# A change to a kernel

A Trainium2 kernel in raw Bass. Each change is traced through the code before it is run; then its result is given, and at the end why.

## The inputs

From the reference program:

~~~python
D_MODEL = 1024
BATCH = 1
SEQ = 512
DEPTH = 1
MEM_TOKENS = 256
D_FF = 2816
NORM_EPS = 1e-6
GDN_HEADS = 4
GDN_HEAD_DIM = 128
GDN_WIDTH = GDN_HEADS * GDN_HEAD_DIM
GDN_CONV = 4
GDN_CHUNK = 64
MOBA_HEADS = 4
MOBA_HEAD_DIM = 64
MOBA_WIDTH = MOBA_HEADS * MOBA_HEAD_DIM
MOBA_BLOCK = 256
MOBA_TOPK = 3
MOBA_Q_BLOCK = 128
MEM_HEADS = 4
MEM_HEAD_DIM = 64
MEM_WIDTH = MEM_HEADS * MEM_HEAD_DIM
D_MIX = GDN_WIDTH + MOBA_WIDTH + MEM_WIDTH
IN_SPLITS = (GDN_WIDTH, GDN_WIDTH, GDN_WIDTH, GDN_WIDTH, GDN_HEADS, GDN_HEADS,
             MOBA_WIDTH, MOBA_WIDTH, MOBA_WIDTH, MEM_WIDTH)
kernel_name = "hymba_gdn_moba_macaron_layer"
_drawn_inputs = setup_inputs
def setup_inputs(seed: int = 0) -> dict:
    key = jax.random.key(seed)
    ks = jax.random.split(key, 24)
    f32 = jnp.float32
    L = DEPTH
    d_in = sum(IN_SPLITS)
    def dense(k, fan_in, fan_out):
        return jax.random.normal(k, (L, fan_in, fan_out), f32) * fan_in ** -0.5
    def gain(k, n):
        return 1.0 + 0.02 * jax.random.normal(k, (L, n), f32)
    dt = jnp.exp(jax.random.uniform(ks[8], (L, GDN_HEADS), f32, math.log(1e-3), math.log(1e-1)))
    return {
        "x": jax.random.normal(ks[0], (BATCH, SEQ, D_MODEL), f32),
        "mem": jax.random.normal(ks[1], (BATCH, MEM_TOKENS, D_MODEL), f32),
        "ffn1_norm": gain(ks[2], D_MODEL),
        "ffn1_w_gate": dense(ks[3], D_MODEL, D_FF),
        "ffn1_w_up": dense(ks[4], D_MODEL, D_FF),
        "ffn1_w_down": dense(ks[5], D_FF, D_MODEL),
        "mix_norm": gain(ks[6], D_MODEL),
        "w_in": dense(ks[7], D_MODEL, d_in),
        "gdn_conv_w": jax.random.normal(ks[9], (L, GDN_CONV, 3 * GDN_WIDTH), f32) * GDN_CONV ** -0.5,
        "gdn_a_log": jnp.log(jax.random.uniform(ks[10], (L, GDN_HEADS), f32, 1.0, 16.0)),
        "gdn_dt_bias": dt + jnp.log(-jnp.expm1(-dt)),
        "gdn_out_norm": gain(ks[11], GDN_HEAD_DIM),
        "moba_q_norm": gain(ks[12], MOBA_HEAD_DIM),
        "moba_k_norm": gain(ks[13], MOBA_HEAD_DIM),
        "mem_norm": gain(ks[14], D_MODEL),
        "w_mem_kv": dense(ks[15], D_MODEL, 2 * MEM_WIDTH),
        "mem_q_norm": gain(ks[16], MEM_HEAD_DIM),
        "mem_k_norm": gain(ks[17], MEM_HEAD_DIM),
        "w_out": dense(ks[18], D_MIX, D_MODEL),
        "ffn2_norm": gain(ks[19], D_MODEL),
        "ffn2_w_gate": dense(ks[20], D_MODEL, D_FF),
        "ffn2_w_up": dense(ks[21], D_MODEL, D_FF),
        "ffn2_w_down": dense(ks[22], D_FF, D_MODEL),
    }
def setup_inputs(seed=0):
    import zlib
    import numpy as np
    out = dict(_drawn_inputs(seed))
    spreads = {}
    factors = {'ffn1_norm': 5.773,
     'mix_norm': 4.022,
     'gdn_out_norm': 20.352,
     'moba_q_norm': 196.241,
     'moba_k_norm': 144.86,
     'mem_norm': 32.981,
     'mem_q_norm': 27.458,
     'mem_k_norm': 33.616,
     'ffn2_norm': 34.517}
    for name, (base, spread) in spreads.items():
        noise = np.random.default_rng([zlib.crc32(name.encode()), seed]).standard_normal(out[name].shape)
        drawn = base * np.exp(spread * noise) if base else spread * noise
        out[name] = __import__('jax').numpy.asarray(drawn.astype(out[name].dtype))
    for name, factor in factors.items():
        out[name] = (out[name] * factor).astype(out[name].dtype)
    return out
~~~

## The kernel

This version passes the check below. Parts that the changes do not touch are left out, as marked.

~~~python
from contextlib import ExitStack
import concourse.bass as bass
from concourse import mybir
F32 = mybir.dt.float32
F32R = mybir.dt.float32r
ALU = mybir.AluOpType
ACT = mybir.ActivationFunctionType
AX = mybir.AxisListType
P = 128
T = 512
NC_ = T // P
D = 1024
KD = D // P
M = 256
MC = M // P
FG = 2816 // 256
# ... lines 17 to 26 left out
PAIR = 512
# ... lines 28 to 34 left out
RING = 3
EARLY = 4
HALF = T // 2
K2 = KD // 2
PIECE = 512
SLOTS = RING * 4
CLASSIC = 3
FAST = FG - CLASSIC
BODY = 18
POOLED = 14
USED = BODY * FAST + 3
LAST_DOWN = BODY * FAST + 4
# ... lines 47 to 62 left out
def build(nc, stream, fast_stream, x_in, mem_in, ab_in, small_in, const_in, out):
    with ExitStack() as ctx:
# ... lines 65 to 76 left out
        def operand(name, at):
            hi, _, low_at = place(f"{name}_hi", [P, K2, HALF], F32R, at=at)
            lo, _, _ = place(f"{name}_lo", [P, K2, HALF], F32R, at=low_at)
            total, _, _ = place(f"{name}_sum", [P, K2, HALF], at=low_at)
# ... lines 81 to 83 left out
        x, _, _ = place("x", [P, KD, T])
        ahi, a_hi0, _ = place("ahi", [P, KD, T], F32R)
        alo, a_lo0, _ = place("alo", [P, KD, T], F32R)
        raw, _, _ = place("raw", [P, RAW, 2048])
        whi, whi_at, _ = place("whi", [P, RING, 2048], F32R)
        wlo, wlo_at, _ = place("wlo", [P, RING, 2048], F32R)
        rbc, _, _ = place("rbc", [P, T])
        cst, _, _ = place("cst", [P, C_N])
        small, _, _ = place("small", [P, S_N])
        rtm, _, _ = place("rtm", [P, 3, NC_])
        rmem, _, _ = place("rmem", [P, 2, MC])
        msq_, _, _ = place("stat_mean", [P, 48])
        root, _, _ = place("stat_root", [P, 48])
        newt, _, _ = place("stat_newton", [P, 48])
        inv0, _, _ = place("stat_inv", [P, 48])
        rqk, _, _ = place("rqk", [P, 8, NC_])
        ratt, _, _ = place("ratt", [P, 6, NC_, 2])
        rmk, _, _ = place("rmk", [P, MC, H])
        gain_qk, _, _ = place("gain_qk", [P, 2])
        gates, _, _ = place("gates", [P, 16, 16])
        picks, _, _ = place("picks", [P, 4], F32R)
        columns_, columns_at, _ = place("columns", [P, P])
        column_parts, _, _ = place("column_parts", [P, 2, 16], F32R, at=columns_at)
        rowmax, _, _ = place("rowmax", [P, 4])
        negmax, _, _ = place("negmax", [P, 4])
        rowsum, _, _ = place("rowsum", [P, 4])
        rowinv, _, _ = place("rowinv", [P, 4])
        cursor[0] = (cursor[0] + 255) // 256 * 256
        mid = cursor[0]
        qkv, _, _ = place("qkv", [P, 12, T])
        z, z_at, _ = place("z", [P, H, T])
        mq, _, _ = place("mq", [P, 2, T])
        mk, _, _ = place("mk", [P, 2, T])
        cq, cq_at, _ = place("cq", [P, 2, T])
        mv, _, _ = place("mv", [P, NC_, M])
        ck, _, _ = place("ck", [P, 2, M])
        cv, _, _ = place("cv", [P, MC, M])
        kt, kt_at, _ = place("kt", [P, NC_, H, P])
        pt, pt_at, _ = place("pt", [P, NC_, H, P])
        xt, xt_at, _ = place("xt", [P, NC_, H, P])
        dec, dec_at, _ = place("dec", [P, H, P])
        at_, at_at, _ = place("at", [P, 2, H, P])
        abr, _, _ = place("abr", [P, MV], at=dec_at)
        abhi, _, nxt = place("abhi", [P, MV], F32R, at=at_at)
        ablo, _, _ = place("ablo", [P, MV], F32R, at=nxt)
        _, spare, _ = place("spare", [P, T])
        top = cursor[0]
        assert top <= base + arena_bytes - 600, (top, base + arena_bytes)
        cin, _, nxt = place("cin", [P, 2, T + 4], at=kt_at)
        sqk, _, _ = place("sqk", [P, 4, T], at=xt_at)
        sqa, _, _ = place("sqa", [P, 4, T], at=z_at)
        blocks_, _, _ = place("blocks", [P, 2 * H, P], F32R, at=xt_at)
        blocks = blocks_[:, :, DH:P]
        pairs_pick, _, _ = place("pairs_pick", [P, 4, DH], F32R, at=z_at + 3 * T * 4)
# ... lines 138 to 145 left out
        mem_ptr, _, _ = place("mem_ptr", [P, 2, MC, P], at=xt_at + two)
# ... lines 147 to 149 left out
        rsb, _, nxt = place("rsb", [P, H, P], at=a_lo0)
        vsb, _, nxt = place("vsb", [P, H, P], at=nxt)
        state, _, _ = place("state", [P, 2, H, P], at=nxt)
        gbuf, _, nxt = place("gbuf", [P, 2, T], at=mid)
        raw_gate, _, _ = place("raw_gate", [P, 2048], at=nxt)
        hhi, _, nxt = place("hhi", [P, 4, T], F32R, at=nxt)
        hlo, _, nxt2 = place("hlo", [P, 4, T], F32R, at=nxt)
        sqx, _, _ = place("sqx", [P, KD, T], at=z_at)
        memx, _, nxt = place("memx", [P, KD, M], at=kt_at)
        memhi, _, nxt = place("memhi", [P, KD, M], F32R, at=nxt)
        memlo, _, nxt = place("memlo", [P, KD, M], F32R, at=nxt)
        memsq, _, _ = place("memsq", [P, KD, M], at=cq_at)
        warm, _, _ = place("warm", [P, T], F32R, at=mid)
        msum, _, _ = place("msum", [P, M], at=at_at + 3 * M * 4)
        p6_at = nxt2
        mksq, _, nxt2 = place("mksq", [P, 2, M], at=nxt2)
        ck_rows, _, _ = place("ck_rows", [P, MC, M], at=spare)
        assert nxt2 <= z_at
        ahi2, _, _ = place("ahi2", [P, KD, T], F32R, at=kt_at)
        alo2, _, _ = place("alo2", [P, KD, T], F32R, at=z_at)
        sqx2, _, nxt2 = place("sqx2", [P, KD, T], at=mid + 2 * T * 4)
# ... lines 171 to 173 left out
        p6, _, nxt2 = place("p6", [P, 2, HALF], at=p6_at)
        u2, _, nxt2 = place("u2", [P, 2, HALF], at=nxt2)
# ... lines 176 to 185 left out
        psum = [ctx.enter_context(nc.psum_tensor(f"bank{i}", [P, T], F32)) for i in range(8)]
# ... lines 187 to 200 left out
        def product(q, r):
# ... lines 202 to 210 left out
        def places(pos, n):
            while n:
                at = (PIECE // 128 + pos) % SLOTS
                m = min(n, SLOTS - at)
                yield at * PIECE, m * PIECE
                pos, n = pos + m, n - m
# ... lines 217 to 220 left out
        def in_ring(parts, at, n):
            return parts[:].rearrange("p s n -> p (s n)")[:, at:at + n]
# ... lines 223 to 246 left out
        cst_in, tables_in, small_sem, out_done = (sem(n) for n in ("cst_in", "tables_in", "small_sem", "out_done"))
        gate_out = sem("gate_out")
# ... lines 249 to 252 left out
        piece_hi, piece_lo = sem("piece_hi"), sem("piece_lo")
# ... lines 254 to 259 left out
        s_ready, f_hi, f_lo, f_down_lo, f_used = (
            sem(n) for n in ("s_ready", "f_hi", "f_lo", "f_down_lo", "f_used"))
# ... lines 262 to 272 left out
        a_hi, a_lo, sq_ready, stat_done = sem("a_hi"), sem("a_lo"), sem("sq_ready"), sem("stat_done")
        rtm_ready, rbc_ps, r_ready = sem("rtm_ready"), sem("rbc_ps"), sem("r_ready")
        gate_done, gate_scaled, silu_done, up_done = (
            sem(n) for n in ("gate_done", "gate_scaled", "silu_done", "up_done"))
        silu_scaled, h_done, h_hi, h_lo = sem("silu_scaled"), sem("h_done"), sem("h_hi"), sem("h_lo")
        down_done, x_added = sem("down_done"), sem("x_added")
# ... lines 279 to 306 left out
        def wslice(parts, u, k, c0, n, width):
            s = u % RING
            return parts[:, s, k * width + c0:k * width + c0 + n]
# ... lines 310 to 316 left out
        STAT_BANKS = [(6, 7), (4, 5), (4, 5)]
        R_BANKS = [7, 5]
# ... lines 319 to 321 left out
        SCORE_BANKS, TURN_BANKS = (2, 3), (7, 0)
        SCAN_BANK, O_BANKS, STAT_BANK = 1, (0, 0, 4, 4), 6
        def first_piece(i):
            k0, k1, u = PIECES[i], PIECES[i + 1], PIECES[i] // 4
            c0 = PAIR * (k0 - 4 * u)
# ... lines 327 to 336 left out
        def _(sp):
            def part(u, c0, c1, done):
                sp.dma_start(raw_unit(u)[:, c0:c1], stream[u:u + 1, :, c0:c1].rearrange("o p n -> (o p) n")
                             ).then_inc(done, 16)
            def unit(u):
                sp.dma_start(raw_unit(u), stream[u:u + 1, :, :].rearrange("o p n -> (o p) n")
                             ).then_inc(raw_in[u % RAW], 16)
            sp.dma_start(small[:], small_in).then_inc(small_sem, 16)
            for i in range(NP):
                k0, k1 = PIECES[i], PIECES[i + 1]
                u, c0, c1, n = first_piece(i)
                part(u, c0, c1, raw_in[u] if i in ENDS else w0_in[n])
                sp.dma_start(x[:, k0:k1, :], x_in[:, k0:k1, :]).then_inc(x_sem[i], 16)
            for i in range(2):
                sp.dma_start(memx[:, 4 * i:4 * i + 4, :], mem_in[:, 4 * i:4 * i + 4, :]).then_inc(mem_sems[i], 16)
            sp.wait_ge(w_lo, 1)
            part(2, 0, 1024, half_in[0])
            part(2, 1024, 2048, raw_in[0])
            sp.dma_start(cst[:, 0:C_LEV], const_in[:, 0:C_LEV]).then_inc(cst_in, 16)
            sp.dma_start(cst[:, C_SEL:C_N], const_in[:, C_SEL:C_N]).then_inc(cst_in, 16)
            sp.wait_ge(w_lo, 2)
            part(3, 0, 1024, half_in[1])
            part(3, 1024, 2048, raw_in[1])
            sp.wait_ge(w_hi, U_MEM + 1)
            unit(EARLY)
            sp.dma_start(abr[:], ab_in).then_inc(tables_in, 16)
            sp.dma_start(cst[:, C_LEV:C_SEL], const_in[:, C_LEV:C_SEL]).then_inc(tables_in, 16)
# ... lines 364 to 367 left out
            def ffn_units(f):
                for i in range(FAST):
                    for g in range(2):
                        if i == 0:
                            sp.wait_ge(w_lo, U_SECOND[f] + 5 + g)
                        else:
                            sp.wait_ge(f_lo, POOLED * (FAST * f + i - 1) + (11, 14)[g])
                        fast(f, i, g)
                    if i > 0:
                        sp.wait_ge(f_down_lo, (FAST + 1) * f + i)
                    elif f == 0:
                        sp.wait_ge(t_lo, 5)
                        sp.wait_ge(t_sum, 4)
                    fast(f, i, 2)
                sp.wait_ge(f_down_lo, (FAST + 1) * f + FAST)
                n = (3 * FAST + 1) * f + 3 * FAST
                sp.dma_start(raw_of(f, 2), fast_stream[n:n + 1, :, :].rearrange("o p n -> (o p) n")
                             ).then_inc(fast_in[2], 16)
            for u in range(EARLY + 1, U_IN):
                sp.wait_ge(w_lo, u + 1 - RAW)
                unit(u)
            ffn_units(0)
            for u in range(U_IN, UNITS):
                if u < U_IN + RAW:
                    sp.wait_ge(f_lo, POOLED * (FAST - 1) + (11, 14)[u % RAW])
                else:
# ... lines 394 to 403 stand in the diff
                pool.wait_ge(w_hi, u + 1)
                parts = 2 if U_SECOND[0] <= u < U_IN or u >= U_FFN[1] else 1
                for c0 in range(0, 2048, 2048 // parts):
                    c1 = c0 + 2048 // parts
                    ins = nc.gpsimd.tensor_tensor(wlo[:, u % RING, c0:c1], raw_unit(u)[:, c0:c1],
                                                  whi[:, u % RING, c0:c1].bitcast(F32), ALU.subtract)
# ... lines 410 to 412 left out
            def piece_low(f, i, q):
# ... lines 414 to 417 left out
                pos = piece_at(i, q)
                pool.wait_ge(f_hi, (BODY * FAST + 4) * f + pos + 1)
                for ring_at, n in places(pos, 1):
                    nc.gpsimd.tensor_tensor(in_ring(wlo, ring_at, n), whole[:, PIECE * at:PIECE * (at + 1)],
                                            in_ring(whi, ring_at, n).bitcast(F32), ALU.subtract).then_inc(f_lo, 1)
# ... lines 423 to 454 left out
            for u in range(U_IN, U_IN + 11):
                if u == U_IN:
                    pool.wait_ge(h_lo, 2 * FG)
# ... lines 458 to 477 left out
        def _(act):
            A = nc.scalar
            def weight_hi(u):
                act.wait_ge(raw_in[u % RAW], u // RAW * 16 + 16)
                if u == U_IN:
                    act.wait_ge(f_used, BODY * (FAST - 1) + 11)
# ... lines 484 to 487 left out
                A.activation(whi[:, u % RING, :], raw_unit(u), ACT.Copy).then_inc(w_hi, 1)
            def sqrt(n, width, c0=0):
                act.wait_ge(mean_ready, n + 1)
                A.activation(root[:, c0:c0 + width], msq_[:, c0:c0 + width], ACT.Sqrt).then_inc(root_ready, 1)
# ... lines 492 to 501 left out
            def part_hi(u, c0, c1, landed, count, done):
                act.wait_ge(landed, count)
                A.activation(whi[:, u % RING, c0:c1], raw_unit(u)[:, c0:c1], ACT.Copy).then_inc(done, 1)
            def x_high(stage, gain, d):
                A.activation(x_hi[stage][:, d, :], x[:, d, :], ACT.Copy, scale=col(gain + d)).then_inc(a_hi, 1)
            def x_square(stage, d):
                A.activation(x_sq[stage][:, d, :], x[:, d, :], ACT.Square).then_inc(sq_ready, 1)
            for i in range(NP):
                u, c0, c1, n = first_piece(i)
# ... lines 511 to 526 left out
            for i in range(2):
# ... lines 528 to 532 left out
                part_hi(2 + i, 0, 1024, half_in[i], 16, piece_hi)
                part_hi(2 + i, 1024, 2048, raw_in[i], 32, w_hi)
            for a in range(2):
                act.wait_ge(gate_done, a + 1)
                A.activation(gbuf[:, a, :], psum[a][:], ACT.Copy).then_inc(gate_out, 1)
# ... lines 538 to 541 left out
            wide_root(0, 0)
            act.wait_ge(ck_ps, 2)
            for c in range(MC):
                A.activation(ck_rows[:, c, :], psum[4 + c][:, 0:M], ACT.Copy).then_inc(ck_raw, 1)
                A.activation(mksq[:, c, :], psum[4 + c][:, 0:M], ACT.Square).then_inc(ck_sq, 1)
# ... lines 547 to 553 stand in the diff
                    if f == 0 and unit == 0 and a == 0:
                        act.wait_ge(w_lo, EARLY + 1)
                    A.activation(hhi[:, 2 * (unit % 2) + a, :], gbuf[:, a, :], ACT.Copy).then_inc(h_hi, 1)
            def t_high(f, j):
                if j == T_B11:
                    act.wait_ge(xn_ready, KD * f + K2)
                elif j in (T_1, T_3, T_2):
                    act.wait_ge(t_sum, 4 * f + j)
                elif j == T_4:
# ... lines 563 to 567 left out
            def pieces_high(f, i, q, n):
                pos = down_at(i) if q == 14 else piece_at(i, q)
                if i == FAST:
                    pos = LAST_DOWN
# ... lines 572 to 586 left out
                elif last < SLOTS:
                    act.wait_ge(f_used, USED * f + 1)
                else:
                    act.wait_ge(f_used, USED * f + last - SLOTS + 2)
                whole = raw_of(f, g) if src == "raw" else sums[f][g][:]
                c0 = PIECE * at
                for ring_at, m in places(pos, n):
                    A.activation(in_ring(whi, ring_at, m), whole[:, c0:c0 + m], ACT.Copy).then_inc(f_hi, m // PIECE)
                    c0 += m
            def p6_copy(f, i, g):
                n = 2 * (FAST * f + i) + g
                act.wait_ge(four_done, n + 1)
                A.activation(p6[:, g, :], psum[2 * g][:, HALF:T], ACT.Copy).then_inc(p6_sb, 1)
            def fast_silu(f, i, e):
                if e == 0:
                    act.wait_ge(x_bank_done, 2 * (FAST * f + i) + 1)
                    act.wait_ge(h_lo, 2 * FG * f + 2 * (i + CLASSIC))
                else:
                    act.wait_ge(y_fixed, 2 * (FAST * f + i) + 1)
                A.activation(gbuf[:, e, :], psum[e][:], ACT.Silu).then_inc(silu_done, 1)
            def fast_hidden_high(f, i):
                for e in range(2):
                    act.wait_ge(h_done, 2 * FG * f + 2 * (i + CLASSIC) + e + 1)
                    A.activation(quarters(hhi, (i + CLASSIC) % 2, e), two(e), ACT.Copy).then_inc(h_hi, 1)
# ... lines 611 to 692 left out
            x_parts(1, S_GM, lambda d: act.wait_ge(x_added, KD * (FG - 1) + d + 1))
            weight_hi(U_IN + 1)
            for n in range(6):
# ... lines 696 to 701 left out
                for q in (2 * n, 2 * n + 1):
                    act.wait_ge(conv_done, q + 1)
                    A.activation(qkv[:, q, :], psum[CONV_BANKS[q % 2]][:], ACT.Silu).then_inc(qkv_ready, 1)
# ... lines 705 to 784 left out
            def result(p):
                c, t = divmod(p, 2)
                act.wait_ge(pv_done, NM + p + 1)
                A.activation(ahi[:, 4 + t, c * P:(c + 1) * P], psum[TURN_BANKS[0]][:, 0:P], ACT.Copy).then_inc(yb_hi, 1)
            def mem_result(t):
                act.wait_ge(ym_ready, NM)
                A.activation(ahi[:, 6 + t, :], cq[:, t, :], ACT.Copy).then_inc(ym_hi, 1)
# ... lines 792 to 801 left out
            def silu_z(t):
                act.wait_ge(p_evac, 22 + t + 1)
                A.activation(z[:, t, :], z[:, t, :], ACT.Silu).then_inc(z_ready, 1)
# ... lines 805 to 939 left out
            for h in range(H):
# ... lines 941 to 943 left out
                A.activation(ahi[:, h, :], qkv[:, 8 + h, :], ACT.Copy).then_inc(y_hi, 1)
# ... lines 945 to 952 left out
        def _(dve):
            V = nc.vector
            links = [0]
            def link(ins):
                links[0] += 1
                ins.then_inc(dve_chain, 1)
                dve.wait_ge(dve_chain, links[0])
            def mean(n, src, dst, scale):
                V.tensor_scalar(dst, src, scale, EPS, ALU.mult, ALU.add).then_inc(mean_ready, 1)
                dve.wait_ge(mean_ready, n + 1)
            def rsqrt(n, width, dst, done, c0=0):
# ... lines 964 to 969 left out
                V.scalar_tensor_tensor(out=dst, in0=t, scalar=1.5, in1=i0, op0=ALU.add,
                                       op1=ALU.mult).then_inc(done, 1)
            def x_low(stage, gain, d):
                dve.wait_ge(a_hi, KD * stage + d + 1)
                V.scalar_tensor_tensor(out=x_lo[stage][:, d, :], in0=x[:, d, :], scalar=col(gain + d),
                                       in1=x_hi[stage][:, d, :].bitcast(F32), op0=ALU.mult,
                                       op1=ALU.subtract).then_inc(a_lo, 1)
            def sum_tiles(sq, done):
                link(V.tensor_tensor(sq[:, 0:4, :], sq[:, 0:4, :], sq[:, 4:8, :], ALU.add))
                link(V.tensor_tensor(sq[:, 0:2, :], sq[:, 0:2, :], sq[:, 2:4, :], ALU.add))
                V.tensor_tensor(sq[:, 0, :], sq[:, 0, :], sq[:, 1, :], ALU.add).then_inc(done, 1)
            def x_stat(stage, n):
# ... lines 982 to 989 left out
                V.tensor_copy(rbc[:], psum[STAT_BANKS[stage][1]][:]).then_inc(r_ready, 1)
                dve.wait_ge(r_ready, stage + 1)
            def x_stat_wide(stage, n):
                sq, b = x_sq[stage], stage // 2
                total, wide = (psum[bank][:] for bank in STAT_BANKS[stage])
                dve.wait_ge(sq_ready, KD * (stage + 1))
                link(V.tensor_tensor(sq[:, 0:4, :], sq[:, 0:4, :], sq[:, 4:8, :], ALU.add))
                if stage == 0:
                    dve.wait_ge(cst_in, 32)
                link(V.tensor_copy(ones_r[b][:, 0:P], ones))
                link(V.tensor_tensor(sq[:, 0:2, :], sq[:, 0:2, :], sq[:, 2:4, :], ALU.add))
                if stage == 0:
# ... lines 1002 to 1014 stand in the diff
                dve.wait_ge(root_ready, n + 1)
                link(V.reciprocal(sq[:, 5, :], sq[:, 4, :]))
# ... lines 1017 to 1023 stand in the diff
                dve.wait_ge(split, count)
                V.tensor_tensor(wlo[:, u % RING, c0:c1], raw_unit(u)[:, c0:c1],
                                whi[:, u % RING, c0:c1].bitcast(F32), ALU.subtract).then_inc(done, 1)
            def mem_low(k0, k1):
                for k in range(k0, k1):
                    dve.wait_ge(mem_hi, k + 1)
                    V.scalar_tensor_tensor(out=memlo[:, k, :], in0=memx[:, k, :], scalar=col(S_GMEM + k),
                                           in1=memhi[:, k, :].bitcast(F32), op0=ALU.mult,
                                           op1=ALU.subtract).then_inc(mem_lo, 1)
            for i in range(NP):
                u, c0, c1, n = first_piece(i)
                if i in ENDS:
                    part_lo(u, c0, c1, w_hi, u + 1, w_lo)
                else:
                    part_lo(u, c0, c1, piece_hi, n + 1, piece_lo)
# ... lines 1039 to 1043 left out
            def mem_fold():
                dve.wait_ge(mem_sq, 1)
                link(V.tensor_tensor(memsq[:, 0:4, :], memsq[:, 0:4, :], memsq[:, 4:8, :], ALU.add))
            def mem_sums():
                link(V.tensor_tensor(memsq[:, 0:2, :], memsq[:, 0:2, :], memsq[:, 2:4, :], ALU.add))
                V.tensor_tensor(msum[:, :], memsq[:, 0, :], memsq[:, 1, :], ALU.add).then_inc(mem_sum, 1)
# ... lines 1050 to 1073 left out
                                ALU.mult).then_inc(ck_ready, 1)
            def gate_scale(f, unit):
                n = 2 * FG * f + 2 * unit
                for a in range(2):
                    dve.wait_ge(gate_done, 2 * CLASSIC * f + 2 * unit + a + 1)
# ... lines 1079 to 1095 stand in the diff
                    V.tensor_tensor(gbuf[:, a, :], psum[2 + a][:], gbuf[:, a, :], ALU.mult).then_inc(h_done, 1)
                if low:
                    hidden_low(f, unit)
            def hidden_low(f, unit):
                n, b = 2 * FG * f + 2 * unit, 2 * (unit % 2)
                for a in range(2):
                    dve.wait_ge(h_hi, n + a + 1)
                    V.tensor_tensor(hlo[:, b + a, :], gbuf[:, a, :], hhi[:, b + a, :].bitcast(F32),
                                    ALU.subtract).then_inc(h_lo, 1)
            def normalize(f):
                gain = (S_G1, S_G2)[f]
                for k in range(KD):
                    V.scalar_tensor_tensor(out=x_norm[f][:, k, :], in0=x[:, k, :], scalar=col(gain + k),
                                           in1=psum[R_BANKS[f]][:], op0=ALU.mult, op1=ALU.mult).then_inc(xn_ready, 1)
            def t_total(f, j):
# ... lines 1111 to 1114 left out
                elif j == T_3:
                    a, b, n = x_block(f, 0, 1), x_block(f, 1, 1), n + 1
                elif j == T_2:
# ... lines 1118 to 1137 left out
            def other_sums(f, i, g):
                r, s_ = raw_of(f, g), sums[f][g]
                V.tensor_tensor(s_[:, 2 * PIECE:3 * PIECE], s_[:, 0:PIECE], r[:, 3 * PIECE:4 * PIECE],
                                ALU.add).then_inc(s_ready, 1)
                dve.wait_ge(s_ready, 4 * (FAST * f + i) + 2 * g + 1)
                V.tensor_tensor(s_[:, 3 * PIECE:4 * PIECE], s_[:, 2 * PIECE:3 * PIECE], r[:, 0:PIECE],
                                ALU.add).then_inc(s_ready, 1)
# ... lines 1145 to 1147 left out
            def down_low(f, i):
                dve.wait_ge(f_hi, (BODY * FAST + 4) * f + down_at(i) + 4)
                c0 = 0
# ... lines 1151 to 1155 left out
            def combine(f, i, g):
# ... lines 1157 to 1161 left out
                V.tensor_tensor(xb[:, HALF:T], yb[:, HALF:T], p6[:, g, :], ALU.add).then_inc(c22_done, 1)
            def fix(f, i, g):
# ... lines 1164 to 1167 left out
                V.tensor_tensor(yb[:, HALF:T], yb[:, HALF:T], u2[:, g, :], ALU.add).then_inc(y_fixed, 1)
            def fast_hidden(f, i):
                for e in range(2):
                    dve.wait_ge(silu_done, 2 * FG * f + 2 * (i + CLASSIC) + e + 1)
# ... lines 1172 to 1175 left out
                    V.tensor_tensor(gbuf[:, e, :], psum[2 + e][:], gbuf[:, e, :], ALU.mult).then_inc(h_done, 1)
            def fast_hidden_low(f, i):
                b = (i + CLASSIC) % 2
                for e in range(2):
                    dve.wait_ge(h_hi, 2 * FG * f + 2 * (i + CLASSIC) + e + 1)
                    V.tensor_tensor(quarters(hlo, b, e), two(e), quarters(hhi, b, e).bitcast(F32),
                                    ALU.subtract).then_inc(h_lo, 1)
            def ffn_add(before, d):
                dve.wait_ge(down_done, before + (d + 1))
                V.scalar_tensor_tensor(out=x[:, d, :], in0=psum[4 + d % 4][:], scalar=0.5, in1=x[:, d, :],
                                       op0=ALU.mult, op1=ALU.add).then_inc(x_added, 1)
            def ffn(f):
                d0 = KD * FG * f
                gate_scale(f, 0)
# ... lines 1190 to 1200 stand in the diff
                    for c in range(MC):
                        V.tensor_copy(cv[:, c, :], psum[4 + c][:, M:2 * M]).then_inc(cv_raw, 1)
                    link(V.tensor_reduce(rmk[:].rearrange("p c h -> p (c h)"),
                                         mksq[:].rearrange("p c (h d) -> p (c h) d", h=H), AX.X, ALU.add))
                normalize(f)
# ... lines 1206 to 1284 left out
                dve.wait_ge(x_added, d0 + KD * (FG - 1))
# ... lines 1286 to 1296 left out
            def evacuate(q, dst):
                dve.wait_ge(p_done, q + 1)
                V.tensor_tensor(dst, psum[in_bank(q)][:], rbc[:], ALU.mult).then_inc(p_evac, 1)
            def conv(q):
# ... lines 1301 to 1309 left out
                V.scalar_tensor_tensor(out=o, in0=i[:, 3:3 + T], scalar=col(w + 3), in1=o,
                                       op0=ALU.mult, op1=ALU.add).then_inc(conv_done, 1)
# ... lines 1312 to 1314 left out
            for q in range(12):
# ... lines 1316 to 1323 left out
                if q == 9:
                    dve.wait_ge(qk_turned, 1)
                    V.tensor_scalar(token_sums(msq_[:, 0:16]), turned_sums, 1.0, EPS, ALU.mult,
                                    ALU.add).then_inc(qk_read, 1)
            def mv_evacuate(c):
# ... lines 1329 to 1332 left out
                V.scalar_tensor_tensor(out=gate_hc(G_A)[:, :, c], in0=tile[:, M:M + H], scalar=rtm[:, 1, c:c + 1],
                                       in1=small[:, S_DT:S_DT + H], op0=ALU.mult, op1=ALU.add).then_inc(dve_chain, 1)
# ... lines 1335 to 1367 left out
            V.tensor_scalar(gate(G_EXP), gate(G_EXP), 1.0, None, ALU.add).then_inc(dve_chain, 1)
# ... lines 1369 to 1508 left out
            def result_low(p):
                c, t = divmod(p, 2)
                dve.wait_ge(yb_hi, p + 1)
                V.tensor_tensor(alo[:, 4 + t, c * P:(c + 1) * P], psum[TURN_BANKS[0]][:, 0:P],
                                ahi[:, 4 + t, c * P:(c + 1) * P].bitcast(F32), ALU.subtract).then_inc(yb_lo, 1)
# ... lines 1514 to 1517 left out
            def scan_r(c):
# ... lines 1519 to 1521 left out
                for h in range(H):
                    V.scalar_tensor_tensor(out=rsb[:, h, :], in0=heads(SCAN_BANK)[:, h, :], scalar=gcol(G_SR, h, c),
                                           in1=qkv[:, 8 + h, c * P:(c + 1) * P], op0=ALU.mult,
                                           op1=ALU.add).then_inc(r_sb, 1)
            def scan_s(c):
# ... lines 1527 to 1529 left out
                else:
                    dve.wait_ge(s_upd, 4 * c)
                    for h in range(H):
                        V.scalar_tensor_tensor(out=state[:, (c + 1) % 2, h, :], in0=state[:, c % 2, h, :],
                                               scalar=gcol(G_EGL, h, c), in1=heads(SCAN_BANK)[:, h, :],
                                               op0=ALU.mult, op1=ALU.add).then_inc(s_upd, 1)
# ... lines 1536 to 1684 left out
            for h in range(H):
# ... lines 1686 to 1690 left out
                if h >= 1:
                    dve.wait_ge(y_hi, h)
                    V.tensor_tensor(alo[:, h - 1, :], qkv[:, 7 + h, :], ahi[:, h - 1, :].bitcast(F32),
                                    ALU.subtract).then_inc(y_lo, 1)
            dve.wait_ge(y_hi, H)
            V.tensor_tensor(alo[:, H - 1, :], qkv[:, 11, :], ahi[:, H - 1, :].bitcast(F32),
                            ALU.subtract).then_inc(y_lo, 1)
            for d in range(KD):
                dve.wait_ge(wo_ps, d + 1)
                V.tensor_tensor(x[:, d, :], x[:, d, :], psum[4 + d % 4][:], ALU.add).then_inc(xo_added, 1)
                if d >= 1:
                    x_low(2, S_G2, d - 1)
# ... lines 1703 to 1710 stand in the diff
            def split_product(dst, w, act_, n, last, flip=False, used=0, count=None):
                terms = ((w[0], act_[0]), (w[0], act_[1]), (w[1], act_[0]))
                if flip:
                    terms = tuple((b, a) for a, b in terms)
                for i, (a, b) in enumerate(terms):
                    ins = E.matmul(dst, a, b, start=(n == 0 and i == 0), stop=(n == last and i == 2))
                    if used and i == 0:
                        ins.then_inc(w_used, int(used))
                    if count is not None and i == 0:
                        ins.then_inc(*count)
                return ins
            def wparts(u, k, c0, n, width):
                return wslice(whi, u, k, c0, n, width), wslice(wlo, u, k, c0, n, width)
# ... lines 1724 to 1738 left out
            def spread(bank, c0, column):
                return E.matmul(psum[bank][:, c0:c0 + P], column, ident, start=True, stop=True)
            def x_spread(stage):
                pe.wait_ge(rtm_ready, 1)
                for c in range(NC_):
                    i = spread(STAT_BANKS[stage][1], c * P, rtm[:, stage, c:c + 1].broadcast_to([P, P]))
# ... lines 1745 to 1751 stand in the diff
                        pe.wait_ge(piece_lo, NP - 1 + k // 4)
                    if k % 4 == 2:
                        pe.wait_ge(w_lo, U_MEM + 1 + k // 4)
                    pe.wait_ge(mem_lo, k + 1)
                    for c in range(MC):
                        i = split_product(psum[4 + c][:], wparts(U_MEM + k // 4, k % 4, 0, 2 * M, 2 * M),
# ... lines 1758 to 1774 left out
            def up_tile(u, a, bank, done, free=None, used=False, stage=0):
                if free is not None:
                    pe.wait_ge(*free)
                for k in range(KD):
                    i = split_product(psum[bank][:], wparts(u, k, a * P, P, 256),
                                      (x_hi[stage][:, k, :], x_lo[stage][:, k, :]), k, KD - 1, used=used and k == 0)
                return i.then_inc(done, 1)
            def down(u, b, free):
                for d in range(KD):
                    if free + d - 3 > 0:
                        pe.wait_ge(x_added, free + d - 3)
                    for k in range(2):
                        i = split_product(psum[4 + d % 4][:], wparts(u, k, d * P, P, D),
                                          (hhi[:, 2 * b + k, :], hlo[:, 2 * b + k, :]), k, 1,
                                          used=d == 0 and k == 0)
                    i.then_inc(down_done, 1)
            def fast_down(f, pos, b, free):
# ... lines 1792 to 1805 stand in the diff
                    if j == T_2:
                        pe.wait_ge(t2_lo, f + 1)
                    else:
                        pe.wait_ge(t_lo, 6 * f + (j if j > T_2 else j + 1))
                (at, _), = places(piece_at(i, q), 1)
                hi, lo, _ = tt[f][j]
                for k in range(K2):
                    w = tuple(in_ring(part, at + k * P, P) for part in (whi, wlo))
                    for m, (a, b) in enumerate(((w[0], hi), (w[0], lo), (w[1], hi))):
                        ins = E.matmul(psum[bank][:, HALF * h:HALF * (h + 1)], a, b[:, k, :],
                                       start=start and k == 0 and m == 0, stop=k == K2 - 1 and m == 2,
                                       skip_group_check=True)
                        if k == 0 and m == 0:
                            ins.then_inc(f_used, 2 if fresh else 1)
                if done is not None:
                    ins.then_inc(done, 1)
# ... lines 1822 to 1826 left out
                seventh(f, i, q + 3, T_2, xb, 1, False, False, four_done)
            def last_three(f, i, g):
                q, xb, yb = 8 + 3 * g, 2 * g, 2 * g + 1
                pe.wait_ge(c22_done, 2 * (FAST * f + i) + g + 1)
                seventh(f, i, q, T_B21, xb, 0, False, g == 0 and i not in LATE, x_bank_done)
# ... lines 1832 to 1838 stand in the diff
                        if i in ENDS:
                            pe.wait_ge(w_lo, k // 4 + 1)
                        else:
                            pe.wait_ge(piece_lo, first_piece(i)[3] + 1)
                    pe.wait_ge(a_lo, k + 1)
                    for bank in range(4):
                        i = split_product(psum[bank][:], wparts(k // 4, k % 4, bank * P, P, PAIR),
                                          (ahi[:, k, :], alo[:, k, :]), k, KD - 1, used=k == 4 and bank == 0)
                        if k == KD - 1:
                            i.then_inc((gate_done, up_done)[bank // 2], 1)
            def ffn(f, stage):
# ... lines 1850 to 1856 stand in the diff
                else:
                    pe.wait_ge(w_lo, u0 + 1)
                    for k in range(KD):
                        pe.wait_ge(a_lo, KD * stage + k + 1)
                        i = split_product(psum[0][:], wparts(u0, k, 0, P, 256),
                                          (x_hi[stage][:, k, :], x_lo[stage][:, k, :]), k, KD - 1,
                                          used=k == 0)
                    i.then_inc(gate_done, 1)
                    up_tile(u0, 1, 1, gate_done, stage=stage)
                    pe.wait_ge(w_lo, u0 + 2)
                    for k in range(KD):
                        if k == KD // 2:
                            x_sums(stage)
                        i = split_product(psum[2][:], wparts(u0 + 1, k, 0, P, 256),
                                          (x_hi[stage][:, k, :], x_lo[stage][:, k, :]), k, KD - 1,
                                          used=k == 0)
                    i.then_inc(up_done, 1)
                    up_tile(u0 + 1, 1, 3, up_done, stage=stage)
                for n in range(1, CLASSIC):
# ... lines 1876 to 1883 stand in the diff
                    pe.wait_ge(w_lo, v + 3)
                    pe.wait_ge(h_lo, n0 + 2 * n)
                    pe.wait_ge(xn_ready, KD * (f + 1))
                    if f == 0 and n == 1:
                        pe.wait_ge(ck_raw, 2)
# ... lines 1889 to 1891 left out
                for i in range(FAST):
                    h = n0 + 2 * (i + CLASSIC)
                    if i == 0:
                        pe.wait_ge(gate_scaled, 2 * CLASSIC * (f + 1))
                    else:
                        pe.wait_ge(silu_done, h)
# ... lines 1898 to 1910 left out
                pe.wait_ge(h_lo, n0 + 2 * FG)
# ... lines 1912 to 1961 left out
            for n in range(6):
                pe.wait_ge(w_lo, U_IN + n + 1)
                if n == 0:
                    for k in range(KD):
                        pe.wait_ge(a_lo, KD + k + 1)
# ... lines 1967 to 2161 left out
            def turn(p, e):
# ... lines 2163 to 2173 left out
                for b in range(n):
                    bank, m = (TURN_BANKS[0], e * n + b) if p < 4 else (TURN_BANKS[e], b)
# ... lines 2176 to 2511 left out
    both = np.stack([w.reshape(P, KD, 256) for w in first[:2]], axis=2).reshape(P, 2, 2048)
# ... lines 2513 to 2542 left out
~~~

## The check

Each version is built for the chip and then run in the instruction-level simulator with its race detector on. The run must end, and the outputs must be finite and agree with the reference within bounds. A version can fail by a data race, a semaphore race, a deadlock, NaN or inf, wrong values, a read of memory that it has not written, or a refusal by the build. The simulator fills memory that was never written with NaN and refuses most reads of bytes that still belong to an earlier tile.

## Change 1, to the kernel above

~~~diff
--- before.py
+++ after.py
@@ -394,10 +394,14 @@
                     sp.wait_ge(w_lo, u + 1 - RAW)
                 unit(u)
             ffn_units(1)
-            for d in range(KD):
+            for d in range(KD - 1):
                 sp.wait_ge(x_added, 2 * KD * FG - KD + d + 1)
                 sp.dma_start(out[:, d, :], x[:, d, :]).then_inc(out_done, 16)
-            sp.wait_ge(out_done, 16 * KD)
+            d = KD - 1
+            for c0, c1 in ((0, HALF), (HALF, T)):
+                sp.wait_ge(x_added, 2 * KD * FG + (c0 > 0))
+                sp.dma_start(out[:, d, c0:c1], x[:, d, c0:c1]).then_inc(out_done, 16)
+            sp.wait_ge(out_done, 16 * (KD + 1))
         @block.gpsimd
         def _(pool):
             def split(u):
@@ -547,7 +551,8 @@
             def silu_scaled_gate(f, unit):
                 for a in range(2):
                     act.wait_ge(gate_scaled, 2 * CLASSIC * f + 2 * unit + a + 1)
-                    A.activation(gbuf[:, a, :], gbuf[:, a, :], ACT.Silu).then_inc(silu_done, 1)
+                    gate_silu = psum[a] if unit == 1 else gbuf[:, a, :]
+                    A.activation(gate_silu[:], gbuf[:, a, :], ACT.Silu).then_inc(silu_done, 1)
             def hidden_high(f, unit):
                 for a in range(2):
                     act.wait_ge(h_done, 2 * FG * f + 2 * unit + a + 1)
@@ -1002,13 +1007,12 @@
                     mem_low(0, 4)
                     part_lo(2, 0, 1024, piece_hi, NP - 1, piece_lo)
                     part_lo(2, 1024, 2048, w_hi, 3, w_lo)
+                    mem_low(4, 8)
                     part_lo(3, 0, 1024, piece_hi, NP, piece_lo)
                     part_lo(3, 1024, 2048, w_hi, 4, w_lo)
                 link(V.tensor_tensor(wide, sq[:, 0, :], sq[:, 1, :], ALU.add))
                 link(V.tensor_copy(sum_hi[b][:], wide))
                 V.tensor_tensor(sum_lo[b][:], wide, sum_hi[b][:].bitcast(F32), ALU.subtract).then_inc(sum_ready, 1)
-                if stage == 0:
-                    mem_low(4, 8)
                 dve.wait_ge(sum_ready, stage + 1)
                 dve.wait_ge(stat_done, stage + 1)
                 mean(n, total, wide, 1.0 / D)
@@ -1017,7 +1021,7 @@
                 link(V.scalar_tensor_tensor(out=total, in0=wide, scalar=-0.5, in1=sq[:, 5, :],
                                             op0=ALU.mult, op1=ALU.mult))
                 link(V.tensor_tensor(total, total, sq[:, 5, :], ALU.mult))
-                V.scalar_tensor_tensor(out=rbc[:], in0=total, scalar=1.5, in1=sq[:, 5, :], op0=ALU.add,
+                V.scalar_tensor_tensor(out=(wide, rbc[:])[b], in0=total, scalar=1.5, in1=sq[:, 5, :], op0=ALU.add,
                                        op1=ALU.mult).then_inc(r_ready, 1)
                 dve.wait_ge(r_ready, stage + 1)
             def part_lo(u, c0, c1, split, count, done):
@@ -1079,17 +1083,18 @@
                     if n >= 2:
                         dve.wait_ge(h_hi, n + a - 1)
                         dve.wait_ge(h_lo, n + a - 1)
-                    product = psum[a]
+                    product, r = psum[a], rbc
                     if n == 0:
                         dve.wait_ge(gate_out, a + 1)
-                        product = gbuf[:, a, :]
-                    V.tensor_tensor(gbuf[:, a, :], product[:], rbc[:], ALU.mult).then_inc(gate_scaled, 1)
+                        product, r = gbuf[:, a, :], psum[R_BANKS[0]]
+                    V.tensor_tensor(gbuf[:, a, :], product[:], r[:], ALU.mult).then_inc(gate_scaled, 1)
             def hidden(f, unit, low=True):
                 n, c = 2 * FG * f + 2 * unit, 2 * CLASSIC * f + 2 * unit
                 for a in range(2):
                     dve.wait_ge(silu_done, n + a + 1)
                     r = psum[R_BANKS[f]] if unit == 0 else rbc
-                    V.tensor_tensor(gbuf[:, a, :], gbuf[:, a, :], r[:], ALU.mult).then_inc(silu_scaled, 1)
+                    gate_silu = psum[a] if unit == 1 else gbuf[:, a, :]
+                    V.tensor_tensor(gbuf[:, a, :], gate_silu[:], r[:], ALU.mult).then_inc(silu_scaled, 1)
                 for a in range(2):
                     dve.wait_ge(up_done, c + a + 1)
                     dve.wait_ge(silu_scaled, c + a + 1)
@@ -1190,11 +1195,12 @@
                 if f == 0:
                     dve.wait_ge(ab_hi, 1)
                     V.tensor_tensor(ablo[:], abr[:], abhi[:].bitcast(F32), ALU.subtract).then_inc(ab_lo, 1)
-                link(V.tensor_copy(psum[R_BANKS[f]][:], rbc[:]))
-                if f == 0:
-                    mem_fold()
+                else:
+                    link(V.tensor_copy(psum[R_BANKS[f]][:], rbc[:]))
                 hidden(f, 0)
                 if f == 0:
+                    link(V.tensor_copy(rbc[:], psum[R_BANKS[f]][:]))
+                    mem_fold()
                     mem_sums()
                     dve.wait_ge(ck_raw, MC)
                     dve.wait_ge(ck_sq, MC)
@@ -1703,8 +1709,13 @@
             x_low(2, S_G2, KD - 1)
             x_stat_wide(2, 8)
             ffn(1)
-            for d in range(KD):
+            for d in range(KD - 1):
                 ffn_add(KD * (2 * FG - 1), d)
+            d = KD - 1
+            for c0, c1 in ((0, HALF), (HALF, T)):
+                dve.wait_ge(down_done, KD * 2 * FG + (c0 > 0))
+                V.scalar_tensor_tensor(out=x[:, d, c0:c1], in0=psum[4 + d % 4][:, c0:c1], scalar=0.5,
+                                       in1=x[:, d, c0:c1], op0=ALU.mult, op1=ALU.add).then_inc(x_added, 1)
         @block.tensor
         def _(pe):
             E = nc.tensor
@@ -1745,7 +1756,7 @@
                 i.then_inc(rbc_ps, 1)
             def mem_keys_values():
                 for k in range(KD):
-                    if k == 4:
+                    if k == 5:
                         pe.wait_ge(cst_in, 32)
                         x_sums(0)
                     if k % 4 == 0:
@@ -1792,14 +1803,16 @@
                 for d in range(KD):
                     if free + d - 3 > 0:
                         pe.wait_ge(x_added, free + d - 3)
-                    for k in range(2):
-                        (at, _), = places(pos + d // 4 * 2 + k, 1)
-                        at += d % 4 * P
-                        i = split_product(psum[4 + d % 4][:], (in_ring(whi, at, P), in_ring(wlo, at, P)),
-                                          (hhi[:, 2 * b + k, :], hlo[:, 2 * b + k, :]), k, 1,
-                                          count=(f_used, 2 if pos == LAST_DOWN else 1) if d == 0 and k == 0
-                                          else (f_used, 2) if d == 4 and k == 0 else None)
-                    i.then_inc(down_done, 1)
+                    halves = f == 1 and pos == LAST_DOWN and d == KD - 1
+                    for c0, c1 in ((0, HALF), (HALF, T)) if halves else ((0, T),):
+                        for k in range(2):
+                            (at, _), = places(pos + d // 4 * 2 + k, 1)
+                            at += d % 4 * P
+                            i = split_product(psum[4 + d % 4][:, c0:c1], (in_ring(whi, at, P), in_ring(wlo, at, P)),
+                                              (hhi[:, 2 * b + k, c0:c1], hlo[:, 2 * b + k, c0:c1]), k, 1,
+                                              count=(f_used, 2 if pos == LAST_DOWN else 1) if d == 0 and k == 0
+                                              else (f_used, 2) if d == 4 and k == 0 else None)
+                        i.then_inc(down_done, 1)
             def seventh(f, i, q, j, bank, h, start, fresh, done=None):
                 pe.wait_ge(f_lo, POOLED * (FAST * f + i) + q + 1)
                 if i == 0:
@@ -1832,7 +1845,15 @@
                 seventh(f, i, q + 1, T_4, yb, 1, False, False)
                 seventh(f, i, q + 2, T_B22, yb, 0, False, False, y_bank_done)
             def first_pair():
-                for k in range(KD):
+                pe.wait_ge(piece_hi, 1)
+                pe.wait_ge(a_hi, 1)
+                for (w, act_), (done, count) in zip(((whi, ahi), (wlo, ahi), (whi, alo)),
+                                                    ((a_hi, 1), (piece_lo, 1), (a_lo, 1))):
+                    pe.wait_ge(done, count)
+                    for bank in range(4):
+                        E.matmul(psum[bank][:], wslice(w, 0, 0, bank * P, P, PAIR), act_[:, 0, :],
+                                 start=w is whi and act_ is ahi, stop=False)
+                for k in range(1, KD):
                     pe.wait_ge(a_hi, k + 1)
                     if k in PIECES:
                         i = PIECES.index(k)
@@ -1850,7 +1871,7 @@
                 n0, u0, d0 = 2 * FG * f, U_FFN[f], KD * FG * f
                 if f == 0:
                     pe.wait_ge(warm_ready, 1)
-                    for _ in range(16):
+                    for _ in range(13):
                         E.matmul(psum[4][:], warm[:, 0:P], warm[:], start=True, stop=True)
                     first_pair()
                     mem_keys_values()
@@ -1876,8 +1897,13 @@
                     v, done = U_SECOND[f] + 3 * (n - 1), 2 * CLASSIC * f + 2 * n
                     pe.wait_ge(w_lo, v + 1)
                     for a in range(2):
-                        up_tile(v, a, a, gate_done, (gate_out, 1 + a) if f == 0 and n == 1 else
-                                (gate_scaled, done - 1 + a), a == 0, stage)
+                        if n == 2:
+                            free = (silu_scaled, done - 1 + a)
+                        elif f == 0:
+                            free = (gate_out, 1 + a)
+                        else:
+                            free = (gate_scaled, done - 1 + a)
+                        up_tile(v, a, a, gate_done, free, a == 0, stage)
                     pe.wait_ge(w_lo, v + 2)
                     for a in range(2):
                         up_tile(v + 1, a, 2 + a, up_done, (h_done, n0 + 2 * n - 1 + a), a == 0, stage)
~~~

### Trace

1. Hunks in order.
 - sp tail: the store of `x[:, 7, :]` becomes two 256-column stores; `x_added`, `out_done`.
 - ACT `silu_scaled_gate`: for unit 1 the Silu output goes to `psum[a]`, banks 0 and 1.
 - DVE `x_stat_wide`: `mem_low(4, 8)` moves before `part_lo(3, ...)`.
 - DVE `x_stat_wide`: for b=0 the inverse root goes to `wide`, bank 7, instead of `rbc`.
 - DVE `gate_scale`, `hidden`: new operands `psum[R_BANKS[0]]` and `psum[a]`.
 - DVE `ffn`: the copy between `rbc` and bank 7 changes direction for f=0; `mem_fold` moves later.
 - DVE tail: the last add is split in halves; `down_done`, `x_added`.
 - PE: `x_sums(0)` at k=5; `fast_down` halves for the last d; `first_pair` k=0 by terms; 13 warm matmuls; the bank-free wait for n=2 becomes `silu_scaled`.

2. sp tail counts. 2*KD*FG = 2*8*11 = 176. Trips d=0..6 wait for 169..175. The halves wait for 176 and 177. DVE supplies 7 + 2 increments after 168, which ends at 177. `out_done` receives 9*16 = 144 and the wait is 16*(KD+1) = 144. The counts close.

3. Down counts. PE at f=1, `pos == LAST_DOWN`, d=7 runs two trips, each with its own `i.then_inc(down_done, 1)`, reaching 176 and 177. DVE waits `KD * 2 * FG + (c0 > 0)`, also 176 and 177. The `count` argument acts only at d=0 and d=4, so `f_used` is unchanged. The PE wait at d=7 is `free + 4`, met by the adds of earlier tiles.

4. Silu in PSUM. Could unit 2's gate tile overwrite it? With n=2, `done` = 6f+4 and the wait is `silu_scaled` >= 6f+3+a. `hidden(f, 1)` has c = 6f+2 and raises the semaphore to 6f+3+a exactly as it finishes reading `psum[a]`. The ACT write to bank a follows `gate_scaled` 6f+2+a+1, which DVE raises after reading the same bank. All three uses are ordered.

5. Could step 4's wait deadlock? Unit 2's `gate_scale` waits on `gate_done`, which now needs `hidden(f, 1)`. The DVE lines that call it are left out, but `gate_scale` already holds `dve.wait_ge(h_lo, n + a - 1)`, which needs unit 1's `hidden_low`. Hence `hidden(f, 1)` already precedes `gate_scale(f, 2)` in the same DVE queue, and no cycle arises. After unit 2, PE waits `gate_scaled` 6(f+1); unit 2's Silu stays in `gbuf`, so banks 0 and 1 are free then.

6. Operand legality. `hidden` for unit 1 reads `psum[a]` and `rbc` (SBUF). `gate_scale` at n=0 reads `gbuf` and bank 7. `hidden(0, 0)` reads `gbuf` and bank 7. The root step reads bank 6 (`total`) and SBUF `sq`, and writes bank 7. Each has one PSUM tensor input, within the limit in the Trainium skill's PSUM page. All are 4-byte.

7. Who writes `rbc` before its first read at f=0? `gate_scale(0, 0)` and `hidden(0, 0)` now use bank 7, written by `x_stat_wide(0, ...)` before `r_ready`. `link(V.tensor_copy(rbc[:], psum[R_BANKS[f]][:]))` fills `rbc` before unit 1's scaling. `normalize(0)` still reads bank 7, and PE's classic down, which reuses bank 7, waits `xn_ready`. For f=1, b = 2//2 = 1 selects `rbc`, and the copy into bank 5 remains. PE's lines between the statistics and the first down are partly left out; the printed ones use banks 4 and 5 for memory tiles.

8. `mem_low(4, 8)` earlier. It needs `mem_hi` 5..8. The ACT lines that raise it are left out, within the loop that also does `part_hi(2 + i, ...)`. The DMA loads of units 2 and 3 wait only `w_lo` 1 and 2, which are done before, so no printed cycle appears. PE at k=4 needs `piece_lo` NP and `mem_lo` 5; both now precede the sum. At k=5 `x_sums(0)` needs the sum, and DVE then waits `stat_done`, which PE can give. This closes.

9. `mem_fold` moves after `hidden(0, 0)`, still before `mem_sums`. It raises only the linked chain, so no printed consumer waits for it earlier. `memsq` begins at `cq_at`, beyond `sqx` (16 KiB from `z_at`: z 8, mq 4, mk 4), and outside `gbuf`, `hhi` and `hlo`, which end before `z_at`.

10. `first_pair`. For k=0 the terms are whi*ahi, wlo*ahi and whi*alo, the same three as before. Only the first has `start` true, per bank. Waits are `piece_hi` 1 and `a_hi` 1, then `piece_lo` 1, then `a_lo` 1. The k=1..7 loop never starts again and stops at k=7; `used` at k=4 is kept. Bank 4 warm matmuls drop to 13, with no increment shown on them.

11. Return to the halves of step 3, now for the bank. d=7 uses `psum[4 + d % 4]` = bank 7, and `c0:c1` are columns 0:256 and 256:512. At 4 bytes, both lie in the same 2 KiB bank. Does anything keep PE off the bank while DVE reads? PE closes the first half, increments `down_done` to 176, and immediately issues six matmuls into columns 256:512. No wait stands between the two trips.

12. DVE, on 176, runs `scalar_tensor_tensor` with `in0=psum[4 + d % 4][:, c0:c1]`, columns 0:256 of bank 7, all 128 partitions. PE's remaining six matmuls of 256 columns take at least 6*107 = 640 ns at full clock. DVE's previous add, d=6, could start one half (about 640 ns) before 176. It costs roughly 600 to 700 ns at one element per cycle plus fixed cost. The read can therefore start while the second half is still being written, and no semaphore forbids it.

13. The bytes are disjoint, and the second `start=True` clears bits but not data, so values would not suffer from the flags. The Trainium skill's PSUM page, however, makes the hazard bank by 32-partition quadrant: a TensorE write and a VectorE read of disjoint columns in one bank still raise a collision. The printed code also separates engines that way: `dve.wait_ge(ck_raw, MC)` stands before DVE reads columns M:2M of banks whose columns 0:M ACT reads, though no data dependence asks for it.

14. Are other new accesses exposed likewise? In unit 1, ACT on `psum[1]` beside DVE on `psum[0]` uses different banks. The split stores touch only SBUF and DRAM, ordered by `x_added`. None repeats the fault.

15. Weighing. Counts, deadlock candidates, operands and values close as far as printed lines show. The one unordered pair is PE's second-half write against DVE's first-half read in bank 7 at the kernel's tail, on every schedule unordered and likely overlapping. The forecast is a PSUM bank conflict; the remaining doubt is whether a check by bytes alone would let the disjoint columns pass.

Verdict before the run: it fails with a data race (chance of passing: 39 in 100).

### Result

The version failed with a data race.

~~~text
PsumBankConflict: PSUM bank conflict (core 0): DVE READ(bank7) and the earlier PE WRITE(bank7) both use PSUM bank 7, partitions 0-31, and nothing orders them: the earlier instruction is PE instruction #6069 and engine DVE is only synchronized with PE instructions through #6063.
Prior Instruction I-11531 :  PE Matmult out=[dt.float32@bank7_set+256:[[512, 128], [1, 256]]] in=[dt.float32r@hhi_121_set+768:[[2048, 128], [1, 256]], dt.float32r@wlo_54_set+6016:[[6144, 128], [1, 128]]] start_tensor_calc=False stop_tensor_calc=True tile_size=(128, 128) tile_position=(0, 0)  update:S[down_done]++1
Current Instruction I-4568 : DVE TensorScalarPtr wait:S[down_done]>=176 out=[dt.float32@x_49_set+3584:[[4096, 128], [1, 256]]] in=[dt.float32@bank7_set:[[512, 128], [1, 256]], 0.5, dt.float32@x_49_set+3584:[[4096, 128], [1, 256]]] op0=AluOpType.mult reverse0=False op1=AluOpType.add reverse1=False apply_transpose=False is_tensor_scalar_addr=False is_scalar_tensor_tensor=True is_tensor_tensor_scan=False negate_second_output=False  update:S[x_added]++1
~~~

## Trying a fix

Steps 11 to 13 found this fault. DVE, released by `down_done` 176 and synchronized through PE #6063, reads bank 7 columns 0:256; PE #6069, the sixth matmul of the second half, writes `bank7_set+256`. The second half needs another bank, and bank 0 is free by then.

~~~diff
--- before.py
+++ after.py
@@ -1715,5 +1715,5 @@
             for c0, c1 in ((0, HALF), (HALF, T)):
                 dve.wait_ge(down_done, KD * 2 * FG + (c0 > 0))
-                V.scalar_tensor_tensor(out=x[:, d, c0:c1], in0=psum[4 + d % 4][:, c0:c1], scalar=0.5,
+                V.scalar_tensor_tensor(out=x[:, d, c0:c1], in0=psum[0 if c0 else 4 + d % 4][:, c0:c1], scalar=0.5,
                                        in1=x[:, d, c0:c1], op0=ALU.mult, op1=ALU.add).then_inc(x_added, 1)
         @block.tensor
@@ -1809,5 +1809,5 @@
                             (at, _), = places(pos + d // 4 * 2 + k, 1)
                             at += d % 4 * P
-                            i = split_product(psum[4 + d % 4][:, c0:c1], (in_ring(whi, at, P), in_ring(wlo, at, P)),
+                            i = split_product(psum[0 if c0 else 4 + d % 4][:, c0:c1], (in_ring(whi, at, P), in_ring(wlo, at, P)),
                                               (hhi[:, 2 * b + k, c0:c1], hlo[:, 2 * b + k, c0:c1]), k, 1,
                                               count=(f_used, 2 if pos == LAST_DOWN else 1) if d == 0 and k == 0
~~~

Only the second half moves, so the first read and the second write use banks 7 and 0. The last hidden tile's `h_lo`, which the last down likely awaits, follows ACT's Silu read of bank 0 through `silu_done`, `h_done` and `h_hi`. All counts stay. The risk is a left-out late user of bank 0, or a second fault at another place; both seem small, since the run had reached the kernel's tail. Chance of passing: 92 in 100.

The patched version passed the check.

The run confirms that with the second half in bank 0 nothing else fails; the patched version was not run on a chip. The patch cures the fault, adds no wait and keeps every overlap and hunk of the change. That bank 0 is free rests partly on left-out lines: `pe.wait_ge(h_lo, n0 + 2 * FG)` is printed, but the last down's call is not.

## Why change 1 failed

Two engines that touch one bank in the same 32-partition quadrant must be ordered, whatever the columns. The rule comes from the Trainium skill's PSUM page, and the check applies it too. Before the change one add waited for all matmuls of d=7.

A chip would be harmed whenever the two overlap, which is likely here: the page's measurements of TensorE writes against VectorE reads at disjoint columns ended in `PSUM_COLLISION`, status 1004, with mostly wrong reads.

The trace in hindsight. The trace's forecast was right, and steps 11 to 13 decided it. The result settles step 15's doubt: the check goes by bank and partitions, not by bytes. The patched version keeps the other hunks, so none of the hunks in steps 4, 5 and 7 to 10 made it fail.

Step 5 rested partly on DVE's left-out lines, step 7 on left-out PE lines, step 8 on the left-out ACT lines for `mem_hi`, and step 10 on the unprinted `ENDS`. The overlap in step 12 is an estimate, not measured.

To carry over. When a PSUM tile's evacuation is split by columns so that it starts before the last matmuls, check that each half has its own bank, or that the first half's read and the later matmuls into its bank are ordered. Check too that the matmuls into the second bank are ordered after that bank's previous reader.
